# A change to a kernel

A Trainium2 kernel in raw Bass. Each change is traced through the code before it is run; then its result is given, and at the end why.

## The inputs

From the reference program:

~~~python
D_MODEL = 2048
BATCH = 1
SEQ = 256
DEPTH = 1
CHUNK = 64
D_MIX = D_MODEL
NORM_EPS = 1e-6
DSA_WIDTH = D_MIX // 2
DSA_HEAD_DIM = 128
DSA_HEADS = DSA_WIDTH // DSA_HEAD_DIM
IDX_HEADS = 16
IDX_DIM = 64
TOPK_MAX = 256
ROPE_THETA = 10000.0
RWKV_WIDTH = D_MIX - DSA_WIDTH
RWKV_HEAD_DIM = 64
RWKV_HEADS = RWKV_WIDTH // RWKV_HEAD_DIM
DECAY_LORA = 64
AICL_LORA = 64
GATE_LORA = 160
GN_EPS = 64e-5
N_GROUPS = 4
EXPERTS_PER_GROUP = 4
N_EXPERTS = N_GROUPS * EXPERTS_PER_GROUP
TOP_K_IN_GROUP = 2
D_EXPERT = 512
DSA_SPLITS = (DSA_WIDTH, DSA_WIDTH, DSA_WIDTH, IDX_HEADS * IDX_DIM, IDX_DIM, IDX_HEADS)
RWKV_SPLITS = (RWKV_WIDTH, DECAY_LORA, RWKV_WIDTH, RWKV_WIDTH, AICL_LORA, GATE_LORA)
DSA_COLS = sum(DSA_SPLITS)
RWKV_COLS = sum(RWKV_SPLITS)
IN_COLS = DSA_COLS + RWKV_COLS
A_HEADS = 8
A_EXPAND = 128
A_HEAD_V = 128
A_WIDTH = A_HEADS * A_EXPAND
A_CHUNK = 16
B_GROUPS = ((128, 1), (512, 4), (2048, 16))
B_HEADS_PER_GROUP = 4
B_HEAD_DIM = 64
C_WIDTH = 768
def setup_inputs(seed=0):
    out = dict(first_inputs(seed))
    for name, value in second_inputs(seed + 1).items():
        if name != "x":
            out[name + "_2"] = value
    return out
def setup_inputs(seed=0):
    import zlib
    import numpy as np
    out = dict(_drawn_inputs(seed))
    spreads = {}
    factors = {'q_gain': 7.277,
     'k_gain': 8.0,
     'k_k': 22.336,
     'k_a': 3.0,
     'ln_x_w': 6.824,
     'ln_x_b': 26.91,
     'b_route_group': 8.0,
     'b_route_expert': 29.315,
     'rel_bias_2': 49.662,
     'mix_norm_pre_2': 5.194,
     'mix_norm_post_2': 86.251,
     'b_gate_2': 37.926,
     'hgrn_norm_w_2': 53.989,
     'conv_b_2': 64.0,
     'conv_ln_g_2': 200.0,
     'conv_ln_b_2': 200.0,
     'mlp_norm_pre_2': 21.656,
     'mlp_norm_post_2': 88.651,
     'g_ffn': 4.797}
    for name, (base, spread) in spreads.items():
        noise = np.random.default_rng([zlib.crc32(name.encode()), seed]).standard_normal(out[name].shape)
        drawn = base * np.exp(spread * noise) if base else spread * noise
        out[name] = __import__('jax').numpy.asarray(drawn.astype(out[name].dtype))
    for name, factor in factors.items():
        out[name] = (out[name] * factor).astype(out[name].dtype)
    return out
~~~

## The kernel

This version passes the check below. Parts that the changes do not touch are left out, as marked.

~~~python
from contextlib import ExitStack
import numpy as np
import concourse.bass as bass
from concourse import mybir
F32 = mybir.dt.float32
F32R = mybir.dt.float32r
U32 = mybir.dt.uint32
ALU = mybir.AluOpType
ACT = mybir.ActivationFunctionType
AX = mybir.AxisListType
P = 128
D = 2048
S = 256
T = S // P
KT = D // P
# ... lines 16 to 18 left out
NB = 512
HD, NH = 128, 8
IH, ID = 16, 64
# ... lines 22 to 24 left out
QCH = 64
# ... lines 26 to 30 left out
NG, EPG = 4, 4
NE = NG * EPG
FE = 512
SLICES = 16
GH, GK = 8, 128
GW = GH * GK
BH, BD = 12, 64
# ... lines 38 to 117 left out
class Ring:
# ... lines 119 to 123 left out
    def load(self, sp, slot, src, k, cols=NB):
# ... lines 125 to 132 left out
    def rest(self, sp, src, iters, body, slots=RING):
        per, base = body // slots, [n - 1 for n in self.loads]
        if iters > 1:
            with sp.Fori(0, iters - 1) as i:
                for j in range(slots, body + slots):
                    ap = src(i, j) if j < body else src(i + 1, j - body)
                    self.load(sp, j % slots, ap, i * per + (base[j % slots] + j // slots + 1), ap.shape[-1])
        for j in range(slots, body):
            ap = src(iters - 1, j)
            self.load(sp, j % slots, ap, base[j % slots] + (iters - 1) * per + j // slots + 1, ap.shape[-1])
        for n in range(slots):
            self.loads[n] = base[n] + iters * per
# ... lines 145 to 149 left out
class Split:
    HALF = KC // 2
    def __init__(self, stage, ring, act, body, ready=None, slots=RING):
        self.ring, self.act, self.body, self.nc = ring, act, body, stage.chip.nc
        self.ready, self.slots = ready is not None, slots
        self.w = [stage.sb(f"w_{n}", [P, 4, self.HALF, NB], F32R) for n in ("hi", "lo")]
        self.a = ready if self.ready else [stage.sb(f"a_{n}", [P, KT, S], F32R) for n in ("hi", "lo")]
        self.hi_done, self.lo_done, self.half_used, self.act_hi, self.act_lo = (
            stage.sem(n) for n in ("hi_done", "lo_done", "half_used", "act_hi", "act_lo"))
    def parts(self, k, t):
        tt = slice(t * P, (t + 1) * P)
        return self.a[0][:, k, tt], self.a[1][:, k, tt]
    def begin_scalar(self, sc, cols=lambda j: NB):
        for q in range(4):
            ks = slice(q * KC, (q + 1) * KC)
# ... lines 165 to 167 left out
    def begin_vector(self, ve, cols=lambda j: NB):
        for q in range(4):
            ks = slice(q * KC, (q + 1) * KC)
# ... lines 171 to 173 left out
            if q < 2:
                self.lo(ve, q, 0, cols(q))
    def begin_tensor(self, pe):
        pe.sem_inc(self.half_used, 2)
    def chunks(self, make, engine, i, first, last, cols=lambda j: NB):
        for j in range(first, last):
# ... lines 180 to 188 left out
    def hi_half(self, sc, j, half, i, cols=NB):
# ... lines 190 to 195 left out
        ks = slice(half * self.HALF, (half + 1) * self.HALF)
        self.nc.scalar.copy(self.w[0][:, self._half(j, half), :, 0:cols],
                            ring.buf[:, slot, ks, 0:cols]).then_inc(self.hi_done, 1)
    def hi(self, sc, j, i, cols=NB):
        for half in range(2):
            self.hi_half(sc, j, half, i, cols)
    def lo_half(self, ve, j, half, i, cols=NB):
        ve.wait_ge(self.hi_done, self._halves(j, half, i))
        ks, q = slice(half * self.HALF, (half + 1) * self.HALF), self._half(j, half)
        self.nc.vector.tensor_tensor(self.w[1][:, q, :, 0:cols], self.ring.buf[:, j % self.slots, ks, 0:cols],
                                     self.w[0][:, q, :, 0:cols].bitcast(F32), ALU.subtract).then_inc(self.lo_done, 1)
    def lo(self, ve, j, i, cols=NB):
        for half in range(2):
            self.lo_half(ve, j, half, i, cols)
    def use_half(self, pe, j, half, i, out, parts, k0, first, last, cols=NB, tiles=T):
# ... lines 211 to 213 left out
        for k in range(self.HALF):
            kk = half * self.HALF + k
            w_hi, w_lo = (w[:, self._half(j, half), k, 0:cols] for w in self.w)
            for t in range(tiles):
                a_hi, a_lo = parts(k0 + kk, t)
                passes = [(a_hi, w_hi), (a_hi, w_lo)] + ([] if a_lo is None else [(a_lo, w_hi)])
                for n, (a, w) in enumerate(passes):
                    mm = self.nc.tensor.matmul(out(t), a, w, start=(first and k == n == 0),
                                               stop=(last and k == self.HALF - 1 and n == len(passes) - 1))
        mm.then_inc(self.half_used if half == 0 else self.ring.free[j % self.slots], 1)
    def use(self, pe, j, i, out, parts, k0, first, last, cols=NB, tiles=T):
        for half in range(2):
            self.use_half(pe, j, half, i, out, parts, k0, first and half == 0, last and half == 1, cols, tiles)
# ... lines 227 to 243 left out
class Chip:
    def __init__(self, nc, ctx, dram):
# ... lines 246 to 248 left out
        self.ring = Ring(nc, lambda n: ctx.enter_context(nc.semaphore(n)),
                         ctx.enter_context(nc.sbuf_tensor("ring", [P, RING, KC, NB], F32)))
        self.cols = ctx.enter_context(nc.sbuf_tensor("cols", [P, P], F32))
    def c(self, name):
        at, n = COL[name]
        return self.const[:, at:at + n]
class Stage:
# ... lines 256 to 259 left out
    def __exit__(self, *error):
        if error[0] is None:
# ... lines 262 to 265 left out
    def sb(self, name, shape, dt=F32):
        return self.ctx.enter_context(self.chip.nc.sbuf_tensor(f"{self.name}_{name}", shape, dt))
# ... lines 268 to 316 left out
def normed(chip, name, x, out, gain, shift=None):
    nc = chip.nc
    with Stage(chip, name) as st:
# ... lines 320 to 324 left out
        with nc.Block() as block:
            @block.scalar
            def _(sc):
# ... lines 328 to 330 left out
                for g in range(0, groups, 2):
                    sc.wait_ge(turned, g + 1)
                    for k in (2 * g, 2 * g + 1):
                        ins = nc.scalar.activation(out[:, k], chip.psum[:, g % 4, k % 2 * S:(k % 2 + 1) * S],
                                                   ACT.Identity, scale=gain[:, k:k + 1],
                                                   bias=0.0 if shift is None else shift[:, k:k + 1])
                    ins.then_inc(left, 1)
            @block.vector
            def _(ve):
# ... lines 340 to 345 left out
                for g in range(1, groups, 2):
                    ve.wait_ge(turned, g + 1)
                    for k in (2 * g, 2 * g + 1):
                        ins = nc.vector.tensor_scalar(out[:, k], chip.psum[:, g % 4, k % 2 * S:(k % 2 + 1) * S],
                                                      gain[:, k:k + 1], 0.0 if shift is None else shift[:, k:k + 1],
# ... lines 351 to 363 left out
def project(chip, name, act, weights, width, dst, first_row, next_weights):
# ... lines 365 to 367 left out
    cols = lambda j: width
    rows = dst[first_row:first_row + S].rearrange("(t p) (b n) -> b p t n", p=P, n=width)
    with Stage(chip, name) as st:
# ... lines 371 to 374 left out
        with nc.Block() as block:
# ... lines 376 to 412 left out
            def _(ve):
# ... lines 414 to 420 left out
                with ve.Fori(0, iters - 1) as i:
                    for b in range(per):
                        split.chunks(split.lo, ve, i, b * KC + 2, (b + 1) * KC + 2, cols)
                        copy(b, i)
                for b in range(per):
                    split.chunks(split.lo, ve, iters - 1, b * KC + 2, min((b + 1) * KC + 2, body), cols)
                    copy(b, iters - 1)
        ring.used(iters, body)
class Modulation:
# ... lines 430 to 434 left out
        at = CC["c_2"][0]
        self.c = lambda k: chip.cols[:, at + k:at + k + 1].broadcast_to([P, 32])
        self.bank = lambda part: chip.psum[:, 6 if part == 1 else 7]
# ... lines 438 to 464 left out
    def leave(self, sc):
        part, nc = self.left, self.chip.nc
        last = part * KT + KT - 1
        sc.wait_ge(self.chip.ring.free[last % RING], self.uses + (last - self.start) // RING + 2)
# ... lines 469 to 475 left out
def sparse_attention(chip, mixT, ada):
# ... lines 477 to 481 left out
    with Stage(chip, "dsa") as st:
# ... lines 483 to 598 left out
        with ExitStack() as inner:
# ... lines 600 to 608 left out
            scored, relued, added, dve, lg, masked, expd, normd, pt, pt_left, ov, ov_left = (
                st.sem(n) for n in ("scored", "relued", "added", "dve2", "logits", "masked", "expd", "normd",
# ... lines 611 to 614 left out
            with nc.Block() as block:
# ... lines 616 to 619 left out
                def _(pe):
                    n = 0
                    for t in range(T):
                        for h2 in range(IH // 2):
                            if n >= 2:
                                pe.wait_ge(relued, n - 1)
                            for j in range(2):
                                lo = j * ID
                                mm = nc.tensor.matmul(bank[:, 2 * (n % 2) + j, 0:keys(t)],
                                                      qiT[lo:lo + ID, h2, t * P:(t + 1) * P],
                                                      kiT[lo:lo + ID, 0:keys(t)], start=True, stop=True)
# ... lines 631 to 670 left out
                def _(sc):
                    n = 0
                    for t in range(T):
                        for h2 in range(IH // 2):
                            sc.wait_ge(scored, n + 1)
                            if n >= 2:
                                sc.wait_ge(added, n - 1)
# ... lines 678 to 707 left out
                def _(ve):
# ... lines 709 to 711 left out
                    for t in range(T):
                        for h2 in range(IH // 2):
                            ve.wait_ge(relued, n + 1)
                            for j in range(2):
# ... lines 716 to 721 left out
                                else:
                                    nc.vector.scalar_tensor_tensor(a, x, w[:, t, h:h + 1], a, ALU.mult,
                                                                   ALU.add).then_inc(added, 1)
                                    ve.wait_ge(added, n + 1)
                            n += 1
                        for c in range(2):
                            lo, adm = c * QCH, (2 * t + c + 1) * QCH
                            step(nc.vector.tensor_copy(work[lo:lo + QCH, t, 0:adm], acc[lo:lo + QCH, t, 0:adm]))
# ... lines 730 to 756 left out
def rwkv(chip, mixT, ada, next_weights):
    nc, d, bank = chip.nc, chip.dram, chip.psum
# ... lines 759 to 766 left out
    half = lambda i: slice(H * i, H * i + H)
    heads = lambda a: a.rearrange("p t (h c) -> p t h c", h=RH)
    with Stage(chip, "rw") as st:
# ... lines 770 to 802 left out
        head = lambda q, hp: slice((2 * q + hp) * RN, (2 * q + hp + 1) * RN)
# ... lines 804 to 813 left out
        at = lambda r0, a, n: d["proj1"][r0:r0 + S, DSA_COLS + a:DSA_COLS + a + n].rearrange("(t p) n -> p t n", p=P)
        mu_of = lambda a, n: row(d["rwkv_shift_mix"][:, a:a + n])
        with nc.Block() as block:
# ... lines 817 to 854 left out
            def _(ve):
# ... lines 856 to 910 left out
                for f in range(8):
                    t, qs = f // 4, slice(f // 2 % 2 * 4, f // 2 % 2 * 4 + 4)
# ... lines 913 to 1007 left out
            def _(pe):
# ... lines 1009 to 1034 left out
                for t in range(T):
                    tt = slice(t * P, (t + 1) * P)
# ... lines 1037 to 1040 left out
                    for b in range(2):
                        n = slice(b * 512, (b + 1) * 512)
# ... lines 1043 to 1071 left out
                for f in range(8):
# ... lines 1073 to 1075 left out
                    for q in range(4 * qh, 4 * qh + 4):
                        for cp in range(2):
                            ts = slice((2 * t + cp) * H, (2 * t + cp + 1) * H)
# ... lines 1079 to 1083 left out
                for t in range(T):
                    pe.wait_ge(masked, 5 + t)
                    for q in range(Q):
                        for cp in range(2):
                            ts = slice((2 * t + cp) * H, (2 * t + cp + 1) * H)
# ... lines 1089 to 1105 left out
                def make_y(i):
# ... lines 1107 to 1111 left out
                    for q in range(Q):
                        x, nt = slot(X, 0, g, q), slot(NT, 0, g, q)
                        for cp in range(2):
                            o = slice(q * H, (q + 1) * H)
# ... lines 1116 to 1166 left out
                for c in range(2 * T):
                    t, cp = divmod(c, 2)
                    s_bank, y_bank = (4, 5, 0, None)[c], 6 - 4 * t
                    if s_bank is not None:
# ... lines 1171 to 1193 left out
                    if s_bank is not None:
# ... lines 1195 to 1250 left out
def square_product(chip, st, act, weights, next_weights, load, begin, leave):
    ring, bank = chip.ring, chip.psum
# ... lines 1253 to 1255 left out
    pair = lambda b: slice((b % 2) * T, (b % 2) * T + T)
    with chip.nc.Block() as block:
        @block.sync
        def _(sp):
            load(sp)
            ring.rest(sp, weights, 1, body)
            if next_weights is not None:
# ... lines 1263 to 1277 left out
        def _(ve):
            split.begin_vector(ve)
            begin(ve)
            for b in range(D // NB):
                split.chunks(split.lo, ve, 0, b * KC + 2, min(b * KC + KC + 2, body))
                ring.done(ve, b * KC + KC - 1, 0, body)
                leave(slice(b * NB, (b + 1) * NB), bank[:, pair(b)]).then_inc(left, 1)
    ring.used(1, body)
def mix_output(chip, mixT, x1, weights, next_weights):
    nc, d = chip.nc, chip.dram
    with Stage(chip, "wout") as st:
        x_in = st.sem("x_in")
        def load_x(sp):
            sp.dma_start(x1[:], d["x"][0].rearrange("(t p) n -> p t n", p=P)).then_inc(x_in, 16)
        square_product(chip, st, mixT, weights, next_weights, load_x, lambda ve: ve.wait_ge(x_in, 16),
                       lambda n, pair: nc.vector.tensor_tensor(x1[:, :, n], x1[:, :, n], pair, ALU.add))
# ... lines 1294 to 1296 left out
    nc, bank = chip.nc, chip.psum
# ... lines 1298 to 1343 left out
class Routing:
    def __init__(self, ctx, nc):
        sb = lambda n, s, dt=F32: ctx.enter_context(nc.sbuf_tensor(f"rt_{n}", s, dt))
        self.parts = [sb(f"a_{n}", [P, KT, S], F32R) for n in ("hi", "lo")]
        self.slot_parts = [sb(f"s_{n}", [P, KT, SLOTS], F32R) for n in ("hi", "lo")]
        self.order = sb("order", [P, NG], mybir.dt.int32)
        self.share, self.slot_share = sb("share", [P, T, EPG]), sb("slot_share", [P, NG, EPG])
def route(chip, y, rt, back, gain, ada):
    nc, d, bank = chip.nc, chip.dram, chip.psum
    N = NG + NE
    with Stage(chip, "route") as st:
        w, b = st.sb("w", [P, KT, N]), st.sb("b", [P, N])
        w_parts = [st.sb(f"w_{n}", [P, KT, N], F32R) for n in ("hi", "lo")]
# ... lines 1357 to 1364 left out
        size, rank, of = st.sb("size", [P, NG]), st.sb("rank", [P, NG]), st.sb("of", [P, NG, NG])
# ... lines 1366 to 1374 left out
        block_of = lambda r: slice(AT[r], AT[r] + CAP[r])
        spare = (5, 6, 7, 0)
        gather = lambda k: bank[:, spare[k % 4], 0:SLOTS]
        with nc.Block() as block:
# ... lines 1379 to 1442 left out
            def _(ve):
# ... lines 1444 to 1477 left out
                step(nc.vector.tensor_scalar(rank[:], size[:], size[:, 0:1], 1.0, ALU.is_lt, ALU.add))
                for o in range(1, NG):
                    step(nc.vector.scalar_tensor_tensor(rank[:], size[:], size[:, o:o + 1], rank[:], ALU.is_lt, ALU.add))
                step(nc.vector.tensor_tensor(of[:], over(rank[:], 1, NG), over(slot[:, 0:NG], 2, NG), ALU.is_equal))
# ... lines 1482 to 1484 left out
                step(nc.vector.tensor_tensor(where[:], pick[:], over(rank[:], 1, T), ALU.mult))
                step(nc.vector.tensor_reduce(mine[:], where[:], AX.X, ALU.add))
                step(nc.vector.tensor_tensor(where[:], pick[:], ahead[:], ALU.mult))
                step(nc.vector.tensor_reduce(place[:], where[:], AX.X, ALU.add))
                step(nc.vector.tensor_scalar(place[:], place[:], 1.0, None, ALU.add))
                for r in range(NG):
                    step(nc.vector.scalar_tensor_tensor(where[:, :, r], mine[:], r + 1.0, place[:], ALU.is_equal, ALU.mult))
                for t in range(T):
                    for r in range(1, NG):
                        step(nc.vector.tensor_scalar(slots[:, t, block_of(r)], slot[:, 0:CAP[r]], where[:, t, r:r + 1],
                                                     None, ALU.is_equal))
                ve.sem_inc(slotted, 1)
                ve.wait_ge(exps, 2)
                step(nc.vector.tensor_reduce(gsum[:], gp[:], AX.X, ALU.add))
                step(nc.vector.reciprocal(gsum[:], gsum[:]))
                step(nc.vector.memset(big[:], -1.0))
                step(nc.vector.tensor_copy(big[:, :, 0:EPG], ep[:]))
                for t in range(T):
                    step(nc.vector.max(top[:, t], big[:, t]))
                    step(nc.vector.memset(key[:], GONE))
                    step(nc.vector.tensor_copy(key[:, 0:2], top[:, t, 0:2]))
                    step(nc.vector.match_replace(kept[:, t], key[:], big[:, t], 3e38))
                step(nc.vector.tensor_scalar(sel[:], kept[:, :, 0:EPG], 1e38, None, ALU.is_gt))
                step(nc.vector.tensor_tensor(ep[:], ep[:], sel[:], ALU.mult))
                step(nc.vector.tensor_reduce(share[:], ep[:], AX.X, ALU.add))
                step(nc.vector.reciprocal(share[:], share[:]))
                step(nc.vector.tensor_tensor(share[:], share[:], gsum[:], ALU.mult))
                step(nc.vector.tensor_tensor(ep[:], ep[:], over(share[:], 2, EPG), ALU.mult))
                ve.sem_inc(weighed, 1)
                step(nc.vector.tensor_scalar(mine[:], mine[:], 1.0, None, ALU.is_equal))
                step(nc.vector.tensor_tensor(rt.share[:], ep[:], over(mine[:], 2, EPG), ALU.mult))
                for k in range(KT):
                    ve.wait_ge(hi_made, k + 1)
                    nc.vector.scalar_tensor_tensor(rt.slot_parts[1][:, k], gather(k), gain[:, k:k + 1],
                                                   rt.slot_parts[0][:, k].bitcast(F32), ALU.mult,
                                                   ALU.subtract).then_inc(lo_made, 1)
                ve.wait_ge(backs, 2)
                for r in range(1, NG):
                    n, at = CAP[r], (r - 1) * S
                    step(nc.vector.tensor_copy(back[0:n, r - 1], bank[0:n, 3 + at // 512, at % 512:at % 512 + S]))
                    step(nc.vector.tensor_copy(rt.slot_share[0:n, r], bank[0:n, 1, r * EPG:(r + 1) * EPG]))
ROUNDS = ((1, 0), (1, 1), (1, 2), (0, 0), (1, 3), (2, 0), (2, 1), (0, 1),
          (2, 2), (2, 3), (3, 0), (0, 2), (3, 1), (3, 2), (3, 3), (0, 3))
def experts(chip, x1, rt, back, he, sums, source, next_weights):
    nc, ring, bank = chip.nc, chip.ring, chip.psum
    n_up, one = 8, 12
    last = len(ROUNDS) - 1
    body = len(ROUNDS) * one
    base = lambda s: n_up + s * one
    rank = lambda s: ROUNDS[s][0]
    tiles = lambda s: T if rank(s) == 0 else 1
    rows = lambda s: P if rank(s) == 0 else CAP[rank(s)]
    low = lambda s, b: (4 if b % 2 == 0 else 6) if rank(s) == 0 else 4 + b
    ends = lambda s: rank(s) > 0 and ROUNDS[s][1] == EPG - 1
    with Stage(chip, "moe") as st:
        split = Split(st, ring, None, body, ready=rt.parts)
        heT = [st.sb(f"heT_{n}", [P, KC, S], F32R) for n in ("hi", "lo")]
        act_done, he_done, turned, heT_hi, heT_lo, added, placed, returned = (
            st.sem(n) for n in ("act_done", "he_done", "turned", "heT_hi", "heT_lo", "added", "placed", "returned"))
        def parts(s):
            if rank(s) == 0:
                return split.parts
            at = slice(AT[rank(s)], AT[rank(s)] + rows(s))
            return lambda k, t: (rt.slot_parts[0][:, k, at], rt.slot_parts[1][:, k, at])
        he_parts = lambda s: lambda k, t: tuple(x[:, k, t * P:t * P + rows(s)] for x in heT)
        flat = lambda k: bank[:, 4 + k].rearrange("p (k s) -> p k s", k=2)
        one_tile = bank[:, 4].rearrange("p (k s) -> p k s", k=KC)
        with nc.Block() as block:
            @block.sync
            def _(sp):
                group = [sp.value_load(rt.order[0:1, r:r + 1], min_val=0, max_val=NG - 1) for r in range(NG)]
                def chunk(i, j):
                    s, q = divmod(j - n_up, one)
                    if s < 0:
                        s, q = 0, j
                    elif s < last and q < n_up:
                        s = s + 1
                    else:
                        q = q if s == last else q - n_up
                        return source(2, group[rank(s)] * EPG + ROUNDS[s][1], q)
                    return source(q // KC, group[rank(s)] * EPG + ROUNDS[s][1], q % KC)
                ring.first(sp, chunk)
                ring.rest(sp, chunk, 1, body)
# ... lines 1568 to 1578 stand in the diff
                            pe.wait_ge(added, 4 * s)
                        if b > 1 and rank(s) == 0:
# ... lines 1581 to 1586 stand in the diff
                    for k in range(KC):
                        for t in range(tiles(s)):
                            at = (k % 2 * T + t if rank(s) == 0 else k) * P
# ... lines 1590 to 1618 stand in the diff
                def f(s, j):
                    n = rows(s)
                    ring.done(sc, j, 0, body)
                    nc.scalar.activation(he[0:n, 0:tiles(s)], bank[0:n, 0:tiles(s)], ACT.Silu).then_inc(act_done, 1)
                def turned_hi(s):
                    sc.wait_ge(turned, s + 1)
                    if rank(s) == 0:
                        for k in range(2):
                            ins = nc.scalar.copy(heT[0][:, 2 * k:2 * k + 2], flat(k))
                    else:
                        ins = nc.scalar.copy(heT[0][:, :, 0:rows(s)], one_tile[:, :, 0:rows(s)])
                    ins.then_inc(heT_hi, 1)
                hi(0, 0, 6)
                f(0, 3)
                hi(0, 6, n_up + 2)
                for s in range(last):
                    turned_hi(s)
                    hi(base(s), 2, 6)
                    f(s + 1, base(s) + 3)
                    hi(base(s), 6, one + 2)
                turned_hi(last)
                hi(base(last), 2, KC)
            @block.vector
            def _(ve):
                lo = lambda j0, first, end: split.chunks(split.lo, ve, 0, j0 + first, j0 + end)
                def f(s):
                    r, e, n = *ROUNDS[s], rows(s)
                    ve.wait_ge(act_done, s + 1)
                    for t in range(tiles(s)):
                        share = rt.share[:, t, e:e + 1] if r == 0 else rt.slot_share[0:n, r, e:e + 1]
                        ins = nc.vector.scalar_tensor_tensor(he[0:n, t], he[0:n, t], share, bank[0:n, 2 + t],
                                                             ALU.mult, ALU.mult)
                    ins.then_inc(he_done, 1)
                def turned_lo(s):
                    ve.wait_ge(heT_hi, s + 1)
                    if rank(s) == 0:
                        for k in range(2):
                            ks = slice(2 * k, 2 * k + 2)
                            ins = nc.vector.tensor_tensor(heT[1][:, ks], flat(k), heT[0][:, ks].bitcast(F32), ALU.subtract)
                    else:
                        n = rows(s)
                        ins = nc.vector.tensor_tensor(heT[1][:, :, 0:n], one_tile[:, :, 0:n],
                                                      heT[0][:, :, 0:n].bitcast(F32), ALU.subtract)
                    ins.then_inc(heT_lo, 1)
                def add(s, b, j):
                    n, cols = rows(s), slice(b * NB, (b + 1) * NB)
                    ring.done(ve, j, 0, body)
                    if rank(s) == 0:
                        ins = nc.vector.tensor_tensor(x1[:, :, cols], x1[:, :, cols], bank[:, low(s, b):low(s, b) + 2],
                                                      ALU.add)
                    elif ROUNDS[s][1] == 0:
                        ins = nc.vector.tensor_copy(sums[0:n, cols], bank[0:n, low(s, b)])
                    else:
# ... lines 1672 to 1699 stand in the diff
    n_up = 4
    one = n_up + KC
    body, last = one * per, SLICES - 1
    rounds, left = divmod(last, per)
    pair = lambda b: 4 if b % 2 == 0 else 6
    base = lambda e: n_up + e * one
    at = lambda i, e, step, first: i * (per * step) + (e * step + first)
    with Stage(chip, "mlp") as st:
        split = Split(st, ring, act, body)
        act_, he = st.sb("act", [P, T, FE]), st.sb("he", [P, T, FE])
        heT = [st.sb(f"heT_{n}", [P, KC, S], F32R) for n in ("hi", "lo")]
        act_done, he_done, turned, heT_hi, heT_lo, added = (
            st.sem(n) for n in ("act_done", "he_done", "turned", "heT_hi", "heT_lo", "added"))
        he_parts = lambda k, t: tuple(x[:, k, t * P:(t + 1) * P] for x in heT)
        def steps(engine, step):
            with engine.Fori(0, rounds) as i:
                for e in range(per):
                    step(i, e)
            for e in range(left):
                step(rounds, e)
        with nc.Block() as block:
            @block.sync
            def _(sp):
                ring.rest(sp, weights, SLICES // per, body)
            @block.tensor
            def _(pe):
                def up(i, j0):
                    for j in range(n_up):
                        split.use(pe, j0 + j, i, lambda t, j=j: bank[:, 2 * (j // KC) + t], split.parts,
                                  j % KC * KC, j % KC == 0, j % KC == KC - 1)
                def down(i, e, j0):
                    pe.wait_ge(heT_lo, at(i, e, 1, 1))
                    for b in range(4):
                        if b > 0:
                            pe.wait_ge(added, at(i, e, 4, b))
                        split.use(pe, j0 + b, i, lambda t, b=b: bank[:, pair(b) + t], he_parts, 0, True, True)
                def turn_he(i, e):
                    pe.wait_ge(he_done, at(i, e, 1, 3))
                    for k in range(KC):
                        for t in range(T):
                            q = k % 2 * T + t
                            mm = nc.tensor.transpose(bank[:, 4 + k // 2, q * P:(q + 1) * P],
                                                     he[:, t, k * P:(k + 1) * P], chip.c("ident"))
                    mm.then_inc(turned, 1)
                def step(i, e):
                    up(i, base(e))
                    down(i, e, base(e) + n_up)
                    pe.wait_ge(added, at(i, e, 4, 4))
                    turn_he(i, e)
                split.begin_tensor(pe)
                up(0, 0)
                turn_he(0, -1)
                steps(pe, step)
                down(rounds, left, base(left))
            @block.scalar
            def _(sc):
                hi = lambda i, j0, first, end: split.chunks(split.hi, sc, i, j0 + first, j0 + end)
                def f(i, e, j):
                    ring.done(sc, j, i, body)
                    sc.wait_ge(he_done, at(i, e, 1, 2))
                    nc.scalar.activation(act_[:], bank[:, 0:2], ACT.Relu).then_inc(act_done, 1)
                def turned_hi(i, e):
                    sc.wait_ge(turned, at(i, e, 1, 1))
                    for k in range(2):
                        ins = nc.scalar.copy(heT[0][:, 2 * k:2 * k + 2], bank[:, 4 + k].rearrange("p (k s) -> p k s", k=2))
                    ins.then_inc(heT_hi, 1)
                def step(i, e):
                    turned_hi(i, e)
                    hi(i, base(e), 2, 6)
                    f(i, e, base(e) + 3)
                    hi(i, base(e), 6, one + 2)
                split.begin_scalar(sc)
                hi(0, 0, 2, 6)
                f(0, -1, 3)
                hi(0, 0, 6, n_up + 2)
                steps(sc, step)
                turned_hi(rounds, left)
                hi(rounds, base(left), 2, KC)
            @block.vector
            def _(ve):
                lo = lambda i, j0, first, end: split.chunks(split.lo, ve, i, j0 + first, j0 + end)
# ... lines 1781 to 1783 left out
                def turned_lo(i, e):
                    ve.wait_ge(heT_hi, at(i, e, 1, 1))
                    for k in range(2):
                        ks = slice(2 * k, 2 * k + 2)
                        ins = nc.vector.tensor_tensor(heT[1][:, ks], bank[:, 4 + k].rearrange("p (k s) -> p k s", k=2),
                                                      heT[0][:, ks].bitcast(F32), ALU.subtract)
                    ins.then_inc(heT_lo, 1)
                def add(i, e, b, j):
                    ring.done(ve, j, i, body)
                    ve.wait_ge(added, at(i, e, 4, b + 1))
                    cols = slice(b * NB, (b + 1) * NB)
                    nc.vector.tensor_tensor(out[:, :, cols], out[:, :, cols], bank[:, pair(b):pair(b) + 2],
                                            ALU.add).then_inc(added, 1)
                def step(i, e):
                    turned_lo(i, e)
                    lo(i, base(e), 2, n_up + 2)
                    f(i, e)
                    for b in range(4):
                        lo(i, base(e), n_up + 2 + b, n_up + 3 + b)
                        add(i, e, b, base(e) + n_up + b)
                ve.sem_inc(added, 1)
                ve.sem_inc(he_done, 1)
                split.begin_vector(ve)
                lo(0, 0, 2, n_up + 2)
# ... lines 1808 to 1810 left out
                for b in range(4):
                    if b < 2:
                        lo(rounds, base(left), 2 + b, 3 + b)
                    add(rounds, left, b, base(left) + b)
# ... lines 1815 to 1817 left out
        mm = nc.tensor.transpose(bank[:, q * P:(q + 1) * P], x, ident)
# ... lines 1819 to 1849 left out
class Ticks:
    def __init__(self, *parts):
        self.now, self.parts = 0, [[part, next(part)] for part in parts]
    def __call__(self):
        for item in self.parts:
            while item[1] is not None and item[1] <= self.now:
                item[1] = next(item[0], None)
        self.now += 1
    def rest(self):
        while any(due is not None for _, due in self.parts):
# ... lines 1860 to 1934 left out
        for x, at in ((self.a, self.C0), (self.g, self.C0 + CW)):
            sp.dma_start(x, d["proj2"][:, at:at + CW].rearrange("(t p) n -> p t n", p=P)).then_inc(self.ag_in, 16)
    def tensor(self, pe, bias):
        chip, nc, bank = self.chip, self.chip.nc, self.chip.psum
# ... lines 1939 to 1958 left out
        nc, bank = self.chip.nc, self.chip.psum
# ... lines 1960 to 1974 left out
        nc, bank, acc, step = self.chip.nc, self.chip.psum, self.acc, Steps(ve, self.dve)
# ... lines 1976 to 2016 left out
class Recurrence:
# ... lines 2018 to 2028 left out
        self.at, self.at01 = tiled(rooms.flat(2 * W, GH * T * P), P), tiled(rooms.slot(0, 0, GH * P), P)
# ... lines 2030 to 2043 left out
        self.after = start + self.FIRST + self.EACH * self.LEVELS
# ... lines 2045 to 2066 left out
    def tensor(self, pe, conv):
        nc, bank = self.chip.nc, self.chip.psum
# ... lines 2069 to 2078 left out
        for n in range(self.LEVELS + 1):
# ... lines 2080 to 2087 left out
            for g in range(GH):
                for t in range(T if n < self.LEVELS else 1):
                    m = g * T + t if n < self.LEVELS else g
                    ks = slice(t * P, (t + 1) * P)
                    qs = ks if n < self.LEVELS else slice(P, 2 * P)
# ... lines 2093 to 2111 left out
        nc, bank, step = self.chip.nc, self.chip.psum, Steps(sc, self.act)
# ... lines 2113 to 2162 left out
    def vector(self, ve):
        nc, bank, step = self.chip.nc, self.chip.psum, Steps(ve, self.dve)
        at_, n = CC["hgrn_lb_logits_2"]
        logits = self.chip.cols[:, at_:at_ + n]
        e, lb, la, l1, kT, pre, suf, qh, kh, at = (self.e, self.lb, self.la, self.l1, self.kT, self.pre, self.suf, self.qh,
                                                   self.kh, self.at)
# ... lines 2169 to 2207 left out
        for lvl in range(self.LEVELS):
# ... lines 2209 to 2217 left out
            if lvl < self.LEVELS - 1:
# ... lines 2219 to 2221 left out
                lo, hi = self.halves(suf, lvl)[0], self.halves(pre, lvl)[1]
                step(nc.vector.tensor_tensor(lo, lo, over(second, 2, h), ALU.add))
# ... lines 2224 to 2251 left out
class DilatedAttention:
# ... lines 2253 to 2286 left out
    def tensor(self, pe, hg):
        chip, nc, bank, n3 = self.chip, self.chip.nc, self.chip.psum, len(GROUPS)
# ... lines 2289 to 2296 left out
        def logits(m):
# ... lines 2298 to 2302 left out
            lo, n = BD * (s % 2), (t + 1) * P
            for g in range(n3):
                h = g * BGH + s
                mm = nc.tensor.matmul(bank[:, 4 + g // 2, g % 2 * S:g % 2 * S + n], self.qT[lo:lo + BD, h // 2, t * P:(t + 1) * P],
                                      self.kT[lo:lo + BD, h // 2, 0:n], start=True, stop=True)
# ... lines 2308 to 2336 left out
    def scalar(self, sc):
        nc, bank, n3 = self.chip.nc, self.chip.psum, len(GROUPS)
# ... lines 2339 to 2342 left out
        for m, (t, s) in enumerate(self.items):
# ... lines 2344 to 2360 left out
            rows = slice(BD * (s % 2), BD * (s % 2) + BD)
            nc.scalar.copy(self.yT[rows, GH + s // 2, t * P:(t + 1) * P], bank[rows, 7, 2 * P:3 * P]).then_inc(self.ov_left, 1)
    def vector(self, ve):
        nc, bank, n3, step = self.chip.nc, self.chip.psum, len(GROUPS), Steps(ve, self.dve)
# ... lines 2365 to 2382 left out
def second_mixers(chip, yT, weights, next_weights):
    nc, ring, d, bank = chip.nc, chip.ring, chip.dram, chip.psum
# ... lines 2385 to 2387 left out
    cols = lambda j: W2 if j < n_in * KC else NB
    rows = d["proj2"].rearrange("(t p) (b n) -> b p t n", p=P, n=W2)
    pair = lambda n: slice(n % 2 * T, n % 2 * T + T)
# ... lines 2391 to 2497 left out
def merge(chip, yT, merged, weights, next_weights):
    nc, ring, d, bank = chip.nc, chip.ring, chip.dram, chip.psum
# ... lines 2500 to 2503 left out
    with Stage(chip, "mg") as st:
# ... lines 2505 to 2508 left out
        with nc.Block() as block:
# ... lines 2510 to 2527 left out
            def _(pe):
                split.begin_tensor(pe)
                for j in range(body):
                    i, c = divmod(j, KC)
                    for half in range(2):
                        k = c * KC + half * split.HALF
                        b = next(b for b, (lo, hi) in enumerate(spans) if lo <= k < hi)
                        u = 3 * i + b
                        first, last = k == spans[b][0], k + split.HALF == spans[b][1]
                        if first and u >= 4:
                            pe.wait_ge(used, u - 3)
                        split.use_half(pe, j, half, 0, lambda t: bank[:, pair(u) + t], split.parts, c * KC, first, last)
# ... lines 2540 to 2554 left out
            def _(ve):
# ... lines 2556 to 2560 left out
                for i in range(rounds):
                    j = i * KC
                    split.chunks(split.lo, ve, 0, j + 2, min(j + 4, body))
# ... lines 2564 to 2566 left out
                    split.chunks(split.lo, ve, 0, j + 4, min(j + 5, body))
                    split.half_done(ve, j + 2)
                    product(i, 1)
                    split.chunks(split.lo, ve, 0, j + 5, min(j + 6, body))
# ... lines 2571 to 2584 left out
def residual(chip, name, x, y, part, post):
    nc, d = chip.nc, chip.dram
    with Stage(chip, name) as st:
# ... lines 2588 to 2591 left out
        with nc.Block() as block:
            @block.sync
            def _(sp):
                at = slice(part * D, (part + 1) * D)
# ... lines 2596 to 2616 left out
def load_order(d):
    win, wout = weight_blocks(d["w_in"][0], W1), weight_blocks(d["w_out"][0], NB)
    gate = d["w_e_gate"][0].rearrange("e (c k p) n -> e c p k n", p=P, k=KC)
    up = d["w_e_up"][0].rearrange("e (c k p) n -> e c p k n", p=P, k=KC)
    down = d["w_e_down"][0].rearrange("e (k p) (b n) -> e b p k n", p=P, n=NB)
    def staggered(i, j, n_up, per):
        one = n_up + KC
        m, q = i * per + (j - n_up) // one, (j - n_up) % one
# ... lines 2625 to 2628 left out
        return (True, m + 1, q) if q < n_up else (False, m, q - n_up)
    def expert(kind, e, q):
        return (gate, up, down)[kind][bass.ds(e, 1), q].rearrange("b p k n -> (b p) k n")
# ... lines 2632 to 2650 left out
def program(nc, d):
    src = load_order(d)
    with ExitStack() as ctx:
# ... lines 2654 to 2670 left out
        x1 = ctx.enter_context(nc.sbuf_tensor("x1", [P, T, D], F32))
        mix_output(chip, actT, x1, src["wout"], ada.source)
        ada.begin()
        with ExitStack() as moe:
            rt = Routing(moe, nc)
            y = actT[:].rearrange("p (t k) s -> p t (k s)", t=T)
            normed_parts(chip, "norm_ffn", x1, y, rt.parts, gain("g_ffn"), ada)
            he, sums = y[:, 0, 0:T * FE].rearrange("p (t n) -> p t n", t=T), y[:, 1]
            back = y[:, 0, T * FE:T * FE + (NG - 1) * S].rearrange("p (r s) -> p r s", s=S)
            route(chip, y, rt, back, gain("g_ffn"), ada)
            ada.end(96)
            experts(chip, x1, rt, back, he, sums, src["moe"], src["stream"])
        with ExitStack() as second:
# ... lines 2684 to 2686 left out
            normed(chip, "norm_mix2", x1, actT, part(1), part(0))
# ... lines 2688 to 2692 left out
            residual(chip, "res1", x1, y1, 2, "mix_norm_post_2")
            normed(chip, "norm_mlp", x1, h2T, part(4), part(3))
# ... lines 2695 to 2700 left out
            residual(chip, "res2", x1, y2, 5, "mlp_norm_post_2")
        with Stage(chip, "store_x") as st:
            stored = st.sem("stored")
            with nc.Block() as block:
                @block.sync
                def _(sp):
                    sp.dma_start(d["out"][0].rearrange("(t p) n -> p t n", p=P), x1[:]).then_inc(stored, 16)
# ... lines 2708 to 2740 left out
~~~

## The check

Each version is built for the chip and then run in the instruction-level simulator with its race detector on. The run must end, and the outputs must be finite and agree with the reference within bounds. A version can fail by a data race, a semaphore race, a deadlock, NaN or inf, wrong values, a read of memory that it has not written, or a refusal by the build. The simulator fills memory that was never written with NaN and refuses most reads of bytes that still belong to an earlier tile. The race detector takes semaphore waits and drains, with what follows from them, as order. Queue order serves between TensorE's matmuls and transposes, except in the row-tile case below; on another engine it does not order a compute instruction's write after an earlier compute instruction's read, whatever the distance. It also counts as data races, when nothing orders them, two engines on one PSUM bank and 32-partition quadrant, reads included; two matmuls from different row tiles of one tiling mode into one bank and quadrant; and two Pool instructions in which different Q7 cores both read or both write the same 16 partitions, the cores being counted from each operand's start partition. A wait on an engine's compute instruction covers its earlier compute instructions. Most reads of SBUF or PSUM bytes last written under another tensor's name are refused, padding included.

## Change 1, to the kernel above

~~~diff
--- before.py
+++ after.py
@@ -1568,11 +1568,13 @@
                 ring.first(sp, next_weights, FEW)
             @block.tensor
             def _(pe):
-                def up(s, j0):
+                def up(s, j0, ended=None):
                     for j in range(n_up):
                         split.use(pe, j0 + j, 0, lambda t, j=j: bank[0:rows(s), 2 * (j // KC) + t], parts(s),
                                   j % KC * KC, j % KC == 0, j % KC == KC - 1, tiles=tiles(s))
-                def down(s, j0):
+                        if ended is not None and j % 2:
+                            give_back(ended, j // 2, 4)
+                def down(s, j0, ended=None):
                     pe.wait_ge(heT_lo, s + 1)
                     for b in range(4):
                         if b == 1 and s:
@@ -1581,6 +1583,8 @@
                             pe.wait_ge(added, 4 * s + b - 1)
                         split.use(pe, j0 + b, 0, lambda t, b=b: bank[0:rows(s), low(s, b) + t], he_parts(s), 0, True, True,
                                   tiles=tiles(s))
+                        if ended is not None:
+                            give_back(ended, b, 0)
                 def turn_he(s):
                     n = rows(s)
                     pe.wait_ge(he_done, s + 1)
@@ -1590,29 +1594,29 @@
                             mm = nc.tensor.transpose(bank[:, 4 + (k // 2 if rank(s) == 0 else 0), at:at + n],
                                                      he[0:n, t, k * P:(k + 1) * P], chip.c("ident")[0:n, 0:n])
                     mm.then_inc(turned, 1)
-                def give_back(s):
+                def give_back(s, b, low_bank):
                     r, n = rank(s), rows(s)
-                    pe.wait_ge(added, 4 * s + 4)
-                    for b in range(4):
-                        if b > 1:
-                            pe.wait_ge(returned, 4 * (r - 1) + b - 1)
-                        for t in range(T):
-                            mm = nc.tensor.matmul(bank[:, 4 + b % 2 * 2 + t], back[0:n, r - 1, t * P:(t + 1) * P],
-                                                  sums[0:n, b * NB:(b + 1) * NB], start=True, stop=True)
-                        mm.then_inc(placed, 1)
-                    pe.wait_ge(returned, 4 * r)
+                    if b == 0:
+                        pe.wait_ge(added, 4 * s + 4)
+                        pe.wait_ge(heT_lo, s + 2)
+                    if b > 1:
+                        pe.wait_ge(returned, 4 * (r - 1) + b - 1)
+                    for t in range(T):
+                        mm = nc.tensor.matmul(bank[:, low_bank + b % 2 * 2 + t], back[0:n, r - 1, t * P:(t + 1) * P],
+                                              sums[0:n, b * NB:(b + 1) * NB], start=True, stop=True)
+                    mm.then_inc(placed, 1)
                 split.begin_tensor(pe)
                 up(0, 0)
                 turn_he(0)
                 for s in range(last):
-                    up(s + 1, base(s))
+                    ended = s - 1 if s and ends(s - 1) else None
+                    up(s + 1, base(s), ended)
+                    if ended is not None:
+                        pe.wait_ge(returned, 4 * rank(ended))
                     down(s, base(s) + n_up)
-                    if ends(s):
-                        give_back(s)
-                    else:
-                        pe.wait_ge(added, 4 * s + 3)
+                    pe.wait_ge(added, 4 * s + 3)
                     turn_he(s + 1)
-                down(last, base(last))
+                down(last, base(last), last - 1)
             @block.scalar
             def _(sc):
                 hi = lambda j0, first, end: split.chunks(split.hi, sc, 0, j0 + first, j0 + end)
@@ -1672,28 +1676,30 @@
                         ve.wait_ge(added, 4 * s)
                         ins = nc.vector.tensor_tensor(sums[0:n, cols], sums[0:n, cols], bank[0:n, low(s, b)], ALU.add)
                     ins.then_inc(added, 1)
-                def give_back(s):
-                    for b in range(4):
-                        cols = slice(b * NB, (b + 1) * NB)
-                        ve.wait_ge(placed, 4 * (rank(s) - 1) + b + 1)
-                        nc.vector.tensor_tensor(x1[:, :, cols], x1[:, :, cols], bank[:, 4 + b % 2 * 2:6 + b % 2 * 2],
-                                                ALU.add).then_inc(returned, 1)
+                def give_back(s, b, low_bank):
+                    cols, at = slice(b * NB, (b + 1) * NB), low_bank + b % 2 * 2
+                    ve.wait_ge(placed, 4 * (rank(s) - 1) + b + 1)
+                    if low_bank == 0:
+                        ve.wait_ge(added, 4 * last + b + 1)
+                    nc.vector.tensor_tensor(x1[:, :, cols], x1[:, :, cols], bank[:, at:at + 2], ALU.add).then_inc(returned, 1)
                 lo(0, 0, n_up + 2)
                 f(0)
                 for s in range(last):
                     turned_lo(s)
-                    lo(base(s), 2, n_up + 2)
+                    for b in range(4):
+                        lo(base(s), 2 + 2 * b, 4 + 2 * b)
+                        if s and ends(s - 1):
+                            give_back(s - 1, b, 4)
                     f(s + 1)
                     for b in range(4):
                         lo(base(s), n_up + 2 + b, n_up + 3 + b)
                         add(s, b, base(s) + n_up + b)
-                    if ends(s):
-                        give_back(s)
                 turned_lo(last)
                 for b in range(4):
                     if b < 2:
                         lo(base(last), 2 + b, 3 + b)
                     add(last, b, base(last) + b)
+                    give_back(last - 1, b, 0)
         ring.used(1, body)
 def feed_forward(chip, act, out, weights, per):
     nc, ring, bank = chip.nc, chip.ring, chip.psum
~~~

### Trace

1. The diff, in order.
   - `up` and `down` gain `ended=None` and call `give_back` after odd chunks (up) or after each block (down).
   - PE `give_back` becomes one block per call. It keeps the `added` wait, adds a `heT_lo` wait, takes its banks from `low_bank`, and loses the closing `returned` wait.
   - The PE loop computes `ended`, waits `returned` before `down`, and always waits `added, 4 * s + 3` before `turn_he`. The last `down` carries `last - 1`.
   - VectorE `give_back` becomes one block, with an extra `added` wait when `low_bank` is 0.
   - The VectorE loop splits `lo` into pairs with a give-back after each. The tail adds a give-back after each `add`.

2. Which rounds end? `ROUNDS[s][1] == 3` with rank above 0 holds at s=4 (rank 1), s=9 (rank 2) and s=14 (rank 3). The loop runs s=0..14, so `ended` is 4 at s=5, 9 at s=10, and otherwise None. Round 14's give-back falls in `down(15, base(15), 14)`. The VectorE loop uses the same condition `s and ends(s - 1)`, and its tail uses `last - 1` = 14. Each engine makes 4 calls for each of the three ranks.

3. Does the split `lo` cover the same chunks? `lo(base(s), 2 + 2 * b, 4 + 2 * b)` for b=0..3 gives 2-3, 4-5, 6-7, 8-9. That equals the old range 2 to n_up+2 = 10.

4. Banks 4 to 7 at s=5: can give-back block 0 overwrite something still wanted? `turn_he(5)` wrote bank 4, and `heT` is made from it by ScalarE and then VectorE. Round 4's adds read banks 4+b.
   - Block 0 waits `added` 4·4+4 = 20, which is all four adds of round 4.
   - It also waits `heT_lo` 4+2 = 6, which is `turned_lo(5)`. That in turn waited `heT_hi` 6, so ScalarE's read is also done.
   - Blocks: b=0 in 4,5; b=1 in 6,7; b=2 in 4,5 after `returned` 1; b=3 in 6,7 after `returned` 2.
   - Then `pe.wait_ge(returned, 4)` precedes `down(5)`, whose blocks use 4 to 7.
   For s=10 the numbers are `added` 40, `heT_lo` 11, `returned` 5 and 6, then 8. These match VectorE's `placed` waits 5..8.

5. The removed stronger wait: formerly, after an ending round, all of its adds and returns preceded `turn_he(s+1)`. Now only `added, 4 * s + 3` does. `turn_he(5)` and `turn_he(10)` write only bank 4, read by add b=0. `turn_he(15)` has rank 0 and writes banks 4 and 5; round 14's adds for those are b=0 and b=1, covered by 59. Banks 6 and 7 are first written at `down(15)` b=1, after `added` 60 from `if b == 1 and s`. The relaxation closes.

6. Does interleaving disturb an open accumulation? After j=1 the group j=0..3 is open in banks 0 and 1, while the give-back starts groups in 4 to 7. The Trainium skill's PSUM page limits the clearing by a `first_mm` matmul to the bank holding its output, so the open sums survive. In `down`, each call follows a completed block, and the banks are 0 to 3 against 4 to 7.

7. Can the engines deadlock at s=5?
   - PE uses chunks 0 and 1 (split in round 4) and waits `added` 20 and `heT_lo` 6. VectorE issued both before its `give_back(4, 0, 4)`.
   - VectorE splits 2 and 3, which need chunks 0 and 1 consumed, then waits `placed` 1. PE supplies that after chunk 1.
   - PE uses 2 and 3 and places block 1. VectorE splits 4 and 5, then returns block 1. PE uses 4 and 5, and block 2 needs `returned` 1, already issued.
   - Chunks 6 and 7 and block 3 (`returned` 2) go likewise. `f(6)` follows on VectorE and needs chunk 3 through ScalarE, which does not wait for any give-back. No cycle.

8. `sums` is overwritten by round 5's `tensor_copy` while PE may still read it for rank 1? All four rank-1 blocks stand before `down(5)` in the PE stream, and `add(5, b)` begins with `ring.done` on `down(5)`'s chunks. A wait on a PE instruction covers its earlier ones, so the read is finished. In the other direction, `added` 20 puts round 4's sums before PE reads them. Round 10 repeats this with 40. After round 14 no one writes `sums`, since round 15 has rank 0.

9. `x1` on VectorE: it is a read and write on one engine, and queue order alone is not enough.
   - `give_back(4, b)` waits `placed`, set after PE saw `added` 20, so round 3's x1 adds (16) are complete.
   - `add(7)` follows `ring.done` on PE work issued after `returned` 4.
   - `give_back(9)` follows that through `added` 40 and `returned` 4.
   - `add(11)` and `add(15)` come after PE's `returned` 8.
   Is the tail open? `add(15, b)` and `give_back(14, b, 0)` touch the same columns back to back. `ve.wait_ge(added, 4 * last + b + 1)` is 61+b, exactly that add's increment. It closes.

10. Banks 0 to 3 in the tail: `up(15)` filled them; ScalarE reads 0,1 in its `f`, VectorE reads 2,3 in its `f`. VectorE's `f(15)` waits `act_done` 16 and raises `he_done` to 16, and `turn_he(15)` waits it. So both readers finish before `down(15)`. Blocks 0 and 1 use 0,1 and 2,3; block 2 waits `returned` 9 and block 3 waits `returned` 10, freeing them for reuse. Bank 4 to 7 readers never meet these matmuls.

11. Tail deadlock: PE does use 0, block 0 (`added` 60, `heT_lo` 16, both earlier on VectorE), use 1 after `added` 60, and block 1. VectorE does `lo` 2, add 0, return 0, `lo` 3, add 1, return 1. `lo` 2 needs chunk 0 used and `lo` 3 needs chunk 1 used, both available. PE's use 2 waits `added` 61, block 2 `returned` 9, use 3 `added` 62, block 3 `returned` 10. VectorE's waits for add 2 and add 3 are then met. It ends with `added` 64, `placed` 12, `returned` 12.

12. Operand legality: the moving and stationary operands of the give-back are unchanged F32 slices starting at partition 0, with one 512-column bank per matmul. VectorE reads two adjacent banks as its only PSUM input, as the Trainium skill's PSUM page requires. `back` occupies y columns 1024 to 1791, outside `he` (0 to 1023). Each of the semaphores `placed`, `returned`, `added` is raised by one engine only, so no wait has rival increments. The stage's exit lines are left out; the final x1 add was already unwaited inside this block before.

13. Weighing: no race, cycle or stale read was found. The changed order of adding into `x1` alters rounding only. The riskiest new access is the tail's give-back into banks 0 to 3 and the same `x1` columns; `he_done` 16, `returned` 9 and 10, and `added` 61+b close it. The forecast is a pass.

Verdict before the run: it passes the check (chance of passing: 90 in 100).

### Result

The version passed the check. It also gave the right result on a Trainium2 chip.

## Why change 1 passed

A near version failed with a data race:

~~~text
RaceCondition: Single-core race (core 0)
READ(x1) without proper synchronization with prior op WRITE(x1) which is DVE instruction #1174, but this READ is only synchronized with DVE instructions through #1171.
Prior Instruction I-12517 : DVE TensorTensor wait:S[slot4_free]>=51 out=[dt.float32@x1_set:[[4096, 128], [2048, 2], [1, 512]]] in=[dt.float32@x1_set:[[4096, 128], [2048, 2], [1, 512]], dt.float32@psum_set+2048:[[4096, 128], [1, 1024]]] op=AluOpType.add  update:S[moe_added]++1
[cut]
~~~

From that version to this one:

~~~diff
--- before.py
+++ after.py
@@ -1680,4 +1680,6 @@
                     cols, at = slice(b * NB, (b + 1) * NB), low_bank + b % 2 * 2
                     ve.wait_ge(placed, 4 * (rank(s) - 1) + b + 1)
+                    if low_bank == 0:
+                        ve.wait_ge(added, 4 * last + b + 1)
                     nc.vector.tensor_tensor(x1[:, :, cols], x1[:, :, cols], bank[:, at:at + 2], ALU.add).then_inc(returned, 1)
                 lo(0, 0, n_up + 2)
~~~

It could most easily have broken in the VectorE tail. There `add(last, b, base(last) + b)` and `give_back(last - 1, b, 0)` update the same columns of `x1` back to back.

The give-back's `placed` wait does not cover that add. PE places block b after its own `split.use`, and for block 0 it has waited only `added` 4·14+4 = 60, while `add(15, 0)` raises `added` to 61. `ve.wait_ge(added, 4 * last + b + 1)` asks for 61+b, exactly that add's increment.

The near version lacks only this guarded wait. Its message names the earlier write as a DVE TensorTensor add on `x1` columns 0 to 511. The PSUM operand starts at element 2048, which is bank 4, and the instruction raises `moe_added`, so it is a rank-0 add with b = 0. The reading instruction is cut off, but the wait that mends the race runs only when `low_bank` is 0, which only the tail passes, so on these columns it is `give_back(14, 0, 0)`. The add is round 15's, because the `placed` wait already covers every add up to `added` 60. "Only synchronized with DVE instructions through #1171" against #1174 agrees.

The deciding rule comes from the check, and the message shows it enforced: VectorE queue order is not enough. The Trainium skill's VectorE page likewise says a same-engine read-after-write is unsafe without a semaphore. What the near version gives on a chip is not run. This version gave the right result there.

The trace in hindsight. Step 9 decided it: it asked whether the back-to-back updates were ordered and closed that with 61+b, the line the near version lacks.

One detail is false. Step 6 says the group is "open in banks 0 and 1". At s=5 `up(6)` has rank 2 and `tiles` = 1, so only bank 0 is open; both are open for `up(11)`. The separation from banks 4 to 7 stands.

Steps 7 and 11 take chunk availability ("need chunks 0 and 1 consumed") from `Split` and ring lines that are left out. The pass settles in the simulator that no deadlock arises. Step 12's stage exit is also left out.

To carry over. When a deferred update moves next to another update of the same SBUF columns on VectorE, check that some wait or an explicit drain covers the immediately preceding one. A wait on a PE result may cover only older adds.
